# A change to a kernel

A Trainium2 kernel in Tile for eight cores. Each change is traced through the code before it is run; then its result is given, and at the end why.

## The reference

~~~python
import jax, jax.numpy as jnp
from jax import lax
import numpy as np
D_MODEL = 2048
BATCH = 1
SEQ = 256
DEPTH = 1
D_MIX = D_MODEL
D_FOX = D_MIX // 2
D_HGRN = D_MIX - D_FOX
FOX_HEADS = 8
FOX_HEAD_DIM = D_FOX // FOX_HEADS
HGRN_EXPAND = 128
HGRN_HEADS = D_HGRN // HGRN_EXPAND
HGRN_DV = D_HGRN // HGRN_HEADS
D_FF = 5632
CONV_WIDTH = 3
PLE_DIM = 256
Q_BLOCK = 128
CHUNK = 64
EPS = 1e-6
OFF_FOX_K = D_FOX
OFF_FOX_V = 2 * D_FOX
OFF_FOX_F = 3 * D_FOX
OFF_HG_Q = OFF_FOX_F + FOX_HEADS
OFF_HG_F = OFF_HG_Q + D_HGRN
OFF_HG_I = OFF_HG_F + D_HGRN
OFF_HG_G = OFF_HG_I + D_HGRN
N_IN = OFF_HG_G + D_HGRN
kernel_name = 'fox_hgrn2_parallel_hybrid_block'
def rms_norm(x, g):
    xf = x.astype(jnp.float32)
    y = xf * lax.rsqrt(jnp.mean(xf * xf, axis=-1, keepdims=True) + EPS)
    return (y * g.astype(jnp.float32)).astype(x.dtype)
def forgetting_attention(q, k, v, f_logit):
    b, s, h, dh = q.shape
    scale = dh ** -0.5
    c = jnp.cumsum(jax.nn.log_sigmoid(f_logit.astype(jnp.float32)), axis=1).transpose(0, 2, 1)
    qh = q.transpose(0, 2, 1, 3)
    kh = k.transpose(0, 2, 1, 3)
    vh = v.transpose(0, 2, 1, 3)
    outs = []
    for blk in range(s // Q_BLOCK):
        q0 = blk * Q_BLOCK
        q1 = q0 + Q_BLOCK
        logits = jnp.einsum('bhqd,bhkd->bhqk', qh[:, :, q0:q1], kh[:, :, :q1]).astype(jnp.float32) * scale
        logits = logits + c[:, :, q0:q1, None] - c[:, :, None, :q1]
        causal = (q0 + jnp.arange(Q_BLOCK))[:, None] >= jnp.arange(q1)[None, :]
        probs = jax.nn.softmax(jnp.where(causal, logits, -jnp.inf), axis=-1)
        outs.append(jnp.einsum('bhqk,bhkd->bhqd', probs.astype(v.dtype), vh[:, :, :q1]))
    o = jnp.concatenate(outs, axis=2)
    return o.transpose(0, 2, 1, 3).reshape(b, s, h * dh)
def hgrn2_recurrence(q, k, v, log_f):
    b, s, h, dk = q.shape
    dv = v.shape[-1]
    n = s // CHUNK
    def to_chunks(t):
        return t.astype(jnp.float32).reshape(b, n, CHUNK, h, t.shape[-1]).transpose(1, 0, 3, 2, 4)
    tri = jnp.arange(CHUNK)[:, None] >= jnp.arange(CHUNK)[None, :]
    def step(state, xs):
        qc, kc, vc, gc = xs
        cum = jnp.cumsum(gc, axis=2)
        o_inter = jnp.einsum('bhtk,bhkv->bhtv', qc * jnp.exp(cum), state)
        rel = jnp.where(tri[:, :, None], cum[:, :, :, None, :] - cum[:, :, None, :, :], -jnp.inf)
        scores = jnp.einsum('bhtk,bhsk,bhtsk->bhts', qc, kc, jnp.exp(rel))
        o_intra = jnp.einsum('bhts,bhsv->bhtv', scores, vc)
        last = cum[:, :, -1:, :]
        new_state = jnp.exp(last[:, :, 0, :])[..., None] * state + jnp.einsum('bhsk,bhsv->bhkv', kc * jnp.exp(last - cum), vc)
        return new_state, o_inter + o_intra
    state0 = jnp.zeros((b, h, dk, dv), jnp.float32)
    _, o = lax.scan(step, state0, (to_chunks(q), to_chunks(k), to_chunks(v), to_chunks(log_f)))
    return o.transpose(1, 0, 3, 2, 4).reshape(b, s, h, dv).astype(q.dtype)
def hgrn_lower_bounds(w_lb):
    cum = jnp.cumsum(jax.nn.softmax(w_lb.astype(jnp.float32), axis=0), axis=0)
    return cum - cum[0:1]
def token_mixer(h, w_in, b_f, lb, g_o, w_out):
    b, s, _ = h.shape
    z = h @ w_in
    fox_shape = (b, s, FOX_HEADS, FOX_HEAD_DIM)
    q_a = z[..., :OFF_FOX_K].reshape(fox_shape)
    k_a = z[..., OFF_FOX_K:OFF_FOX_V].reshape(fox_shape)
    v_a = z[..., OFF_FOX_V:OFF_FOX_F].reshape(fox_shape)
    f_a = z[..., OFF_FOX_F:OFF_HG_Q] + b_f
    y_fox = forgetting_attention(q_a, k_a, v_a, f_a)
    hg_shape = (b, s, HGRN_HEADS, HGRN_EXPAND)
    hv_shape = (b, s, HGRN_HEADS, HGRN_DV)
    q_b = z[..., OFF_HG_Q:OFF_HG_F]
    f_b = z[..., OFF_HG_F:OFF_HG_I].astype(jnp.float32)
    i_b = z[..., OFF_HG_I:OFF_HG_G]
    g_b = z[..., OFF_HG_G:]
    log_f = jnp.logaddexp(jnp.log(lb), jnp.log1p(-lb) + jax.nn.log_sigmoid(f_b))
    k_b = (1.0 - lb) * jax.nn.sigmoid(-f_b)
    o_b = hgrn2_recurrence(q_b.reshape(hg_shape), k_b.reshape(hg_shape), i_b.reshape(hv_shape), log_f.reshape(hg_shape))
    o_b = rms_norm(o_b, g_o) * jax.nn.silu(g_b.reshape(hv_shape))
    y = jnp.concatenate([y_fox, o_b.reshape(b, s, D_HGRN)], axis=-1)
    return y @ w_out
def conv_ffn(h, w_up, conv_w, conv_b, w_down):
    s = h.shape[1]
    u = h @ w_up
    u_pad = jnp.pad(u, ((0, 0), (CONV_WIDTH - 1, 0), (0, 0)))
    u = sum(conv_w[j] * u_pad[:, j:j + s] for j in range(CONV_WIDTH)) + conv_b
    gate, up = jnp.split(u, 2, axis=-1)
    return (jax.nn.silu(gate) * up) @ w_down
def setup_float32(seed: int = 0) -> dict:
    key = jax.random.key(0)
    ks = jax.random.split(key, 20)
    f32 = jnp.float32
    def nrm(k, shape, fan_in):
        return jax.random.normal(k, shape, f32) * fan_in ** -0.5
    def gain(k, shape):
        return 1.0 + 0.01 * jax.random.normal(k, shape, f32)
    return {
        'x': jax.random.normal(ks[0], (BATCH, SEQ, D_MODEL), f32),
        'p': jax.random.normal(ks[1], (DEPTH, BATCH, SEQ, PLE_DIM), f32),
        'g_mix_pre': gain(ks[2], (DEPTH, D_MODEL)),
        'w_in': nrm(ks[3], (DEPTH, D_MODEL, N_IN), D_MODEL),
        'b_fox_f': jax.random.uniform(ks[4], (DEPTH, FOX_HEADS), f32, minval=1.0, maxval=4.0),
        'w_hgrn_lb': 0.1 * jax.random.normal(ks[5], (DEPTH, D_HGRN), f32),
        'g_hgrn_out': gain(ks[6], (DEPTH, HGRN_DV)),
        'w_out': nrm(ks[7], (DEPTH, D_MIX, D_MODEL), D_MIX),
        'g_mix_post': gain(ks[8], (DEPTH, D_MODEL)),
        'g_ffn_pre': gain(ks[9], (DEPTH, D_MODEL)),
        'w_up': nrm(ks[10], (DEPTH, D_MODEL, 2 * D_FF), D_MODEL),
        'conv_w': nrm(ks[11], (DEPTH, CONV_WIDTH, 2 * D_FF), CONV_WIDTH),
        'conv_b': 0.01 * jax.random.normal(ks[12], (DEPTH, 2 * D_FF), f32),
        'w_down': nrm(ks[13], (DEPTH, D_FF, D_MODEL), D_FF),
        'g_ffn_post': gain(ks[14], (DEPTH, D_MODEL)),
        'g_ple_in': gain(ks[15], (DEPTH, D_MODEL)),
        'w_ple_gate': nrm(ks[16], (DEPTH, D_MODEL, D_MODEL), D_MODEL),
        'w_ple_proj': nrm(ks[17], (DEPTH, PLE_DIM, D_MODEL), PLE_DIM),
        'g_ple_post': gain(ks[18], (DEPTH, D_MODEL)),
    }
def reference_float32(x, p, g_mix_pre, w_in, b_fox_f, w_hgrn_lb, g_hgrn_out, w_out, g_mix_post,
              g_ffn_pre, w_up, conv_w, conv_b, w_down, g_ffn_post,
              g_ple_in, w_ple_gate, w_ple_proj, g_ple_post):
    lbs = hgrn_lower_bounds(w_hgrn_lb)
    h = x
    for i in range(DEPTH):
        mix = token_mixer(rms_norm(h, g_mix_pre[i]), w_in[i], b_fox_f[i], lbs[i], g_hgrn_out[i], w_out[i])
        h = h + rms_norm(mix, g_mix_post[i])
        ff = conv_ffn(rms_norm(h, g_ffn_pre[i]), w_up[i], conv_w[i], conv_b[i], w_down[i])
        h = h + rms_norm(ff, g_ffn_post[i])
        e = p[i] @ w_ple_proj[i]
        gate = jax.nn.sigmoid(rms_norm(h, g_ple_in[i]) @ w_ple_gate[i])
        h = h + rms_norm(e * gate, g_ple_post[i])
    return h
_drawn_inputs = setup_float32
def setup_float32(seed=0):
    import zlib
    import numpy as np
    out = dict(_drawn_inputs(seed))
    spreads = {}
    factors = {'g_mix_pre': 3.495,
     'g_hgrn_out': 34.377,
     'g_mix_post': 35.768,
     'g_ffn_pre': 40.4,
     'conv_b': 41.867,
     'g_ffn_post': 184.293,
     'g_ple_in': 175.018,
     'g_ple_post': 200.0}
    for name, (base, spread) in spreads.items():
        noise = np.random.default_rng([zlib.crc32(name.encode()), seed]).standard_normal(out[name].shape)
        drawn = base * np.exp(spread * noise) if base else spread * noise
        out[name] = __import__('jax').numpy.asarray(drawn.astype(out[name].dtype))
    for name, factor in factors.items():
        out[name] = (out[name] * factor).astype(out[name].dtype)
    return out
def setup_inputs():
    return {k: jnp.asarray(v).astype(jnp.bfloat16) for k, v in setup_float32(0).items()}
def reference(**inputs):
    out = reference_float32(**{k: v.astype(jnp.float32) for k, v in inputs.items()})
    return jax.tree.map(lambda v: v.astype(jnp.bfloat16), out)
~~~

## The kernel

This version passes the check below. Parts that the changes do not touch are left out, as marked.

~~~python
import numpy as np
import concourse.bass as bass
from concourse import mybir
from concourse.libnrt import PhysicalAddress, get_dma_mask_from_physical, logical_to_physical_core_id
ACTF = mybir.ActivationFunctionType
ALU = mybir.AluOpType
AX = mybir.AxisListType
BF = mybir.dt.bfloat16
HF = mybir.dt.float16
F32 = mybir.dt.float32
EPS = 1e-6
D = 2048
G8 = [list(range(8))]
HS = (64, 32, 16, 8, 4, 2, 1)
def input_shard_spec():
    a = ("core_a", "core_b", "hbm")
    c = ("hbm", "core_a", "core_b")
    return {
        "x": (None, None, "hbm"),
        "w_in": (None, "hbm", None),
        "g_mix_pre": (None, "hbm"),
        "w_out": (None, None, c),
# ... lines 23 to 31 left out
def _constants():
# ... lines 33 to 43 left out
        cols.append(same & (s32 % (2 * h) < h) & (t32 % (2 * h) >= h))
    cols.append(s32 == t32)
    cols.append(np.where(s < t, -1e30, 0.0))
    return np.concatenate(cols, axis=1).astype(mybir.dt.np(BF))
def kernel(tc, ins, outs):
    nc = tc.nc
    pid = nc.sync.partition_id()
    E = mybir.EngineType
    with (
        tc.sbuf_pool(name="sb", bufs=1) as sb,
        tc.sbuf_pool(name="wk", bufs=2) as wk,
        tc.psum_pool(name="ps", bufs=1) as pp,
        tc.manual_schedule(engines={E.PE, E.Activation, E.DVE, E.Pool, E.SP}),
    ):
        _body(tc, nc, ins, outs, pid, sb, wk, pp)
def _body(tc, nc, ins, outs, pid, sb, wk, pp):
    act, vec, pool, pe, sp = nc.scalar, nc.vector, nc.gpsimd, nc.tensor, nc.sync
    share = {"fs00": "Yh0", "fs01": "Yf0", "fs10": "Yh1", "fs11": "Yf1", "fr00": "w_k", "fr01": "w_hg",
             "fr10": "w_v", "fr11": "x", "HP0": "w_hf", "HP1": "w_hq", "ZG0": "EK", "ZG1": "EQ", "HB0": "w_q", "HB1": "w_if", "HG": "EB",  "w_mx": "hT",
             "w_g": "w_o", "aT0": "prod", "uc0": "cst", "cb0": "snd0", "cb1": "snd1", "cb2": "snd2",
             "mg_m0": "r_hf", "mg_m1": "r_hq", "h_m0": "gg", "h_m1": "ge", "mg_f0": "r_k", "mg_f1": "r_hg",
             "h_f0": "r_v", "h_f1": "r_if", "t_z0": "gs", "t_z1": "ro", "u_z0": "r_q", "u_z1": "rB", "z0": "zt", "z1": "ab",
             "t_q": "t_hq", "t_k": "t_hq", "t_hg": "t_hq"}
    def S(name, shape, dt=BF):
        return sb.tile(shape, dt, name=name, tag=share.get(name, name))
    def W(name, shape, dt=BF):
        return wk.tile(shape, dt, name=name)
    def P(bank, name, shape, dt=F32):
        return pp.tile(shape, dt, name=name, tag=f"b{bank}")
    def mm(out, lhsT, rhs, start, stop):
        return pe.matmul(out, lhsT, rhs, start=start, stop=stop, skip_group_check=True)
    def after(inst, other):
        tc.add_manual_dep(inst.ins, other.ins.name,
                          mybir.DependencyInfo(mybir.DependencyClass.Sync, mybir.DependencyReason.DATA),
                          reason="placed by hand")
    slot_of = [(j % 4) * 2 + j // 4 for j in range(8)]
    epst = S("epst", [128, 1], F32)
    vec.memset(epst[:], EPS)
    def rsqrt(out, ssum, n):
        act.activation(out, ssum, ACTF.Ln, scale=1.0 / n, bias=epst[:])
        act.activation(out, out, ACTF.Exp, scale=-0.5)
    pair = pid // 2
    x = S("x", [128, 2, 1024])
    xsrc = ins["x"][0].rearrange("(a p) f -> p a f", p=128)
# ... lines 88 to 90 left out
    gv = S("gv", [13, 128])
    sp.dma_start(out=gv[0:8, :], in_=ins["g_mix_pre"][0].rearrange("(k f) -> k f", f=128))
    const = nc.inline_tensor(_constants(), name="mix_consts")
    cst = S("cst", list(const.shape))
    c_seg = cst[:, 0:1024]
    c_pre = cst[:, 1024:1152]
    c_msk = cst[:, 1152:1344]
    c_cau = cst[:, 1344:1472]
    win = ins["w_in"][0].rearrange("(kt p) n -> p kt n", p=128)
    def load_in(name, off, gate=None, n=256):
        t = S(name, [128, 8, n])
        d = sp.dma_start(out=t[:, :, 0:256], in_=win[:, :, bass.ds(pair * 256 + off, 256)])
        if gate is not None:
            after(d, gate)
        return t
    w_hf = load_in("w_hf", 4104)
    w_hq = load_in("w_hq", 3080)
    mine = {e: e.partition_id() % 2 for e in (act, vec)}
    other = {e: (e.partition_id() + 1) % 2 for e in (act, vec)}
# ... lines 110 to 122 left out
    def warm(bank, n):
        pw = P(bank, "pwarm", [128, 256])
        for _ in range(n):
            mm(pw[:], c_one, onec[:], True, True)
    AT = S("AT", [128, 2, 128], HF)
# ... lines 128 to 131 left out
    H = [S(f"H{b}", [128, 8, 256], HF) for b in range(2)]
    fs = [[S(f"fs{b}{p}", [128, 8, 128]) for p in range(2)] for b in range(2)]
    def gather(cc, sem, dst, src):
        inc = cc.remote_dma_broadcast_einops(dst, src, remote_sem=sem, repeat="R p f -> S p R f")
        cc.wait_inc(sem, inc, acquire=[dst])
    names = ("ss", "hf", "hq", "if", "q", "k", "hg", "v")
    width = {"ss": 2, "if": 258}
    recv = {n: S("r_" + n, [128, width.get(n, 256)], F32) for n in names}
    flat = [t[:] for t in Yh + Yf] + [STm[0][:], STm[1][:], H[0][:], H[1][:]] + [recv[n][:] for n in names]
    with tc.collective(replica_groups=G8, shared_outs=flat, sems=len(flat)) as cc:
        def sendbuf(n):
            w = width.get(n, 256)
            return sb.tile([128, w], F32, name="s_" + n, tag=f"snd{names.index(n) % 3}")
        def swap(n, src):
            sem = cc.sems[8 + names.index(n)]
            for arm in tc.SwitchCoreId([mybir.EngineType.Pool], n=128):
                dst = logical_to_physical_core_id(arm.logical ^ 1, arm.node_id_4, trn_type="TRN2")
                pa = PhysicalAddress.from_phys(dst)
                cc.remote_dma(recv[n][:], src[:], remote_sem=sem, pid=pa.pnc, routing_id=pa.rid,
                              dma_engine_mask=get_dma_mask_from_physical(arm.pa.phys, dst))
            cc.wait_inc(sem, 16, acquire=[recv[n][:]])
        ss = S("ss", [128, 2, 2], F32)
        s0 = S("s0", [128, 2], F32)
        rx = S("rx", [128, 2], F32)
        warm(5, 9)
        pg = P(6, "pg", [128, 8], BF)
        pe.transpose(pg[:], gv[0:8, :], ident[0:8, 0:8])
        gT = S("gT", [128, 8], F32)
        hT_ = S("hT", [128, 8, 256], HF)
        hT = [hT_[:, k, :] for k in range(8)]
        ptx = [P(g, f"ptx{g}", [128, 4, 128], BF) for g in range(4)]
        def evac(g):
            a, k0 = g // 2, 4 * (g % 2)
            o = hT_[:, k0 : k0 + 4, 128 * a : 128 * a + 128]
            if g != 1:
                vec.tensor_tensor(o, ptx[g][:], gT[:, k0 : k0 + 4].unsqueeze(2).to_broadcast([128, 4, 128]), ALU.mult)
            else:
                for k in range(4):
                    act.activation(o[:, k, :], ptx[g][:, k, :], ACTF.Copy, scale=gT[:, k0 + k : k0 + k + 1])
        for a in range(2):
            for kt in range(8):
                pe.transpose(ptx[2 * a + kt // 4][:, kt % 4, :], x[:, a, 128 * kt : 128 * kt + 128], ident[:])
        def square(a):
            ja = S(f"ja{a}", [128, 512])
            jv = S(f"jv{a}", [128, 512])
            act.activation(ja[:], x[:, a, 0:512], ACTF.Square, accum_out=ss[:, a, 0:1])
            return vec.scalar_tensor_tensor(jv[:], x[:, a, 512:1024], 1.0, x[:, a, 512:1024], ALU.mult, ALU.mult,
                                            accum_out=ss[:, a, 1:2])
        sq = square(0)
        vec.tensor_copy(gT[:], pg[:])
# ... lines 182 to 186 left out
        sso = sendbuf("ss")
        vec.tensor_tensor(sso[:], ss[:, :, 0], ss[:, :, 1], ALU.add)
        swap("ss", sso)
        w_if = load_in("w_if", 5128, sq, 258)
        def tokmajor(bank, name, w, hook=None):
            ps = P(bank, name, [128, 2, 256])
            for b in range(2):
                if b and hook:
                    hook()
                for kt in range(8):
                    m = mm(ps[:, b, :], hT[kt][:, 128 * b : 128 * b + 128], w[:, kt, 0:256], b == 0 and kt == 0, kt == 7)
            return ps, m
        def featmajor(bank, name, w):
            ps = P(bank, name, [128, 2, 256])
            for h in range(2):
                for kt in range(8):
                    m = mm(ps[:, h, :], w[:, kt, 128 * h : 128 * h + 128], hT[kt], h == 0 and kt == 0, kt == 7)
            return ps, m
        def tok(ps, e, which, b=None):
            c = bass.ds(which[e] * 128, 128)
            return ps[:, :, c] if b is None else ps[:, b, c]
        def send_feat(n, ps):
            o = sendbuf(n)
            act.copy(o[:].unsqueeze(1), ps[:, bass.ds(other[act], 1), :])
            swap(n, o)
        def sum_feat(n, ps):
            t = S(f"t_{n}", [128, 256], F32)
            vec.tensor_tensor(t[:].unsqueeze(1), ps[:, bass.ds(mine[vec], 1), :], recv[n][:].unsqueeze(1), ALU.add)
            return t
# ... lines 216 to 228 left out
        w_q = load_in("w_q", 0, m_hf)
# ... lines 230 to 262 left out
        w_k = load_in("w_k", 1024, m_if)
# ... lines 264 to 277 left out
        EB = S("EB", [128, 2, 8, 128], HF)
# ... lines 279 to 293 left out
        w_v = load_in("w_v", 2048, m_q)
        send_feat("q", ps_q)
        EK = S("EK", [128, 2, 8, 128], HF)
        EQ = S("EQ", [128, 2, 8, 128], HF)
        def products(e, b, c, which=(0, 1)):
            for dst, src, skip in [((EK, kT, 1), (EQ, qT, 0))[i] for i in which]:
                l0 = 1 if c == 0 and b == skip else 4 * c
                l1 = 4 * c + 4
                e.tensor_tensor(dst[:, b, l0:l1, :], EB[:, b, l0:l1, :],
                                src[:, b, :].unsqueeze(1).to_broadcast([128, l1 - l0, 128]), ALU.mult)
# ... lines 304 to 321 left out
        w_o = S("w_o", [128, 16, 256])
        osrc = ins["w_out"][0].rearrange("(kt p) n -> p kt n", p=128)
        def load_o(gate, q):
            d = sp.dma_start(out=w_o[:, 8 * q : 8 * q + 8, :], in_=osrc[:, 8 * q : 8 * q + 8, :])
            after(d, gate)
# ... lines 327 to 361 left out
        prod = S("prod", [128, 2, 192], F32)
# ... lines 363 to 388 left out
        def hook():
            mm(pS[:, 0:128], fq[:, 0:128], fk[:, 0:128], False, True)
            mm(pS[:, 128:384], fq[:, 128:256], fk[:], False, True)
            mm(pO[:, 0, :], iv[:, 0, :], AT[:, 0, :], True, True)
            mm(pO[:, 1, :], iv[:, 0, :], A01[:], False, False)
            mm(pO[:, 1, :], iv[:, 1, :], AT[:, 1, :], False, True)
            pe.transpose(pg2[:], gv[:], ident[0:13, 0:13])
# ... lines 396 to 401 left out
        def softexp(b):
            act.activation(Pr[:, rng[b]], pS[:, rng[b]], ACTF.Exp, bias=nmx[:, b : b + 1], accum_out=sm[:, b : b + 1])
# ... lines 404 to 424 left out
        PT = S("PT", [128, 3, 128], HF)
# ... lines 426 to 445 left out
        warm(3, 14)
        def load(gate, out, in_):
            d = sp.dma_start(out=out, in_=in_)
            after(d, gate)
        w_u = S("w_u", [128, 16, 2, 704])
        usrc = ins["w_up"][0].rearrange("(kt p) n -> p kt n", p=128)
        def load_u(gate, q0, q1):
            for q in range(q0, q1):
                k = 2 * (q // 2)
                load(gate, w_u[:, k : k + 2, q % 2, :], usrc[:, k : k + 2, bass.ds(pid * 704 + 5632 * (q % 2), 704)])
# ... lines 456 to 464 left out
        for half in range(2):
            cols = bass.ds(pid * 704 + 5632 * half, 704)
            load(y_done, cwr[3 * half : 3 * half + 3, :], ins["conv_w"][0][:, cols])
            load(y_done, cwr[6 + half : 7 + half, :], ins["conv_b"][0:1, cols])
        pt = S("pt", [128, 2, 256])
        load(y_done, pt[:], ins["p"][0, 0].rearrange("(a p) f -> p a f", p=128))
        w_pr = S("w_pr", [128, 2, 256])
        load(y_done, w_pr[:], ins["w_ple_proj"][0].rearrange("(k p) n -> p k n", p=128))
        load_u(y_done, 5, 6)
        def stats(b, name, src, gpost, res):
            st = S(f"st_{name}{b}", [128, 3], F32)
            mg = S(f"mg_{name}{b}", [128, 256], F32)
            j1, j2, j3 = (W(f"j{i}", [128, 256]) for i in range(3))
            vec.tensor_tensor(mg[:], src, gpost, ALU.mult)
            act.activation(j1[:], src, ACTF.Square, accum_out=st[:, 0:1])
            vec.scalar_tensor_tensor(j2[:], mg[:], 2.0, res, ALU.mult, ALU.mult, accum_out=st[:, 1:2])
            m = act.activation(j3[:], mg[:], ACTF.Square, accum_out=st[:, 2:3])
            return st, mg, m
        def post_rstd(b, name, ST):
            rd = S(f"rd_{name}{b}", [128, 3], F32)
            r = S(f"r_{name}{b}", [128, 2], F32)
            vec.tensor_reduce(rd[:], ST[:].rearrange("p r f -> p f r"), AX.X, ALU.add)
            rsqrt(r[:, 0:1], rd[:, 0:1], D)
            return rd, r
        def pre_rstd(b, name, rd, r, ssq):
            q = S(f"q_{name}{b}", [128, 1], F32)
            vec.scalar_tensor_tensor(q[:], rd[:, 2:3], r[:, 0:1], rd[:, 1:2], ALU.mult, ALU.add)
            vec.scalar_tensor_tensor(q[:], q[:], r[:, 0:1], ssq, ALU.mult, ALU.add)
            rsqrt(r[:, 1:2], q[:], D)
            return q
        def residual(b, name, mg, r, res, dt=F32):
            h = S(f"h_{name}{b}", [128, 256], dt)
            vec.scalar_tensor_tensor(h[:], mg[:], r[:, 0:1], res, ALU.mult, ALU.add)
            return h
        def featurize(b, name, t, gpre, bank, dt, idn):
            pT = P(bank, f"pT_{name}{b}", [128, 2, 128], dt)
            o = S(f"o_{name}{b}", [128, 2, 128], dt)
            for m in range(2):
                pe.transpose(pT[:, m, :], t[:, 128 * m : 128 * m + 128], idn[:])
            d = vec.tensor_tensor(o[:], pT[:], gpre.unsqueeze(2).to_broadcast([128, 2, 128]), ALU.mult)
            return o, d, pT
        def project(b):
            pM = P(5 + b, f"pM{b}", [128, 256])
            gates = []
            for half, Y in ((1, Yh[b]), (0, Yf[b])):
                for k in range(8):
                    i = mm(pM[:], Y[:, k, :], w_o[:, 8 * half + k, :],
                           half == 1 and k == 0, half == 0 and k == 7)
                gates.append(i)
            st, mg, m = stats(b, "m", pM[:], gp["g_mix_post"][:], xo[:, b, :])
            gather(cc, cc.sems[4 + b], STm[b][:], st[:])
            return mg, m, gates
        def mix_norm(b, mg, rd, r, bank):
            q = pre_rstd(b, "m", rd, r, s0[:, b : b + 1])
            h = residual(b, "m", mg, r, xo[:, b, :])
            hn = S(f"hn{b}", [128, 256], HF)
            vec.tensor_scalar(hn[:], h[:], r[:, 1:2], None, ALU.mult)
            o, d, pT = featurize(b, "m", hn, gT2[:, 0:2], bank, HF, identh)
            gather(cc, cc.sems[6 + b], H[b][:], o[:].rearrange("p m t -> p (m t)"))
            if b == 1:
                vec.tensor_tensor(og[:], pT[:], gT2[:, 2:4].unsqueeze(2).to_broadcast([128, 2, 128]), ALU.mult)
                act.activation(sq1[:], q[:], ACTF.Ln, scale=1.0 / D, bias=epst[:])
                act.activation(sq1[:], sq1[:], ACTF.Exp, scale=0.5)
            return h, q, d
        w_mx = S("w_mx", [128, 16, 128])
        ubank = ((0, 1, 2), (3, 4, 7))
        NS = (4, 4, 3)
        pU = [None, None]
        def up_banks(b):
            pU[b] = [P(ubank[b][i], f"pU{b}{i}", [128, 4, 128]) for i in range(3)]
        def up_mm(b, slot, kt):
            w = w_mx[:, kt, :] if slot == 10 else w_u[:, kt, slot % 2, 128 * (slot // 2) : 128 * (slot // 2) + 128]
            mm(pU[b][slot // 4][:, slot % 4, :], w, H[b][:, slot_of[kt // 2], 128 * (kt % 2) : 128 * (kt % 2) + 128],
               kt == 0 and slot % 4 == 0, kt == 15)
        def up(b, KO, k0=0):
            for kt in range(k0, KO):
                for slot in range(10):
                    up_mm(b, slot, kt)
            for i in range(3):
                for kt in range(KO, 16):
                    for slot in range(4 * i, min(4 * i + 4, 10)):
                        up_mm(b, slot, kt)
            for kt in range(16):
                up_mm(b, 10, kt)
        sq1 = S("sq1", [128, 1], F32)
        og = S("og", [128, 2, 128], HF)
        mg0, m0, g0 = project(0)
        load_u(m0, 6, 9)
        rd0, r0 = post_rstd(0, "m", STm[0])
        mg1, m1, g1 = project(1)
        pcw = P(3, "pcw", [128, 6, 8], BF)
        for j in range(5):
            pe.transpose(pcw[:, j, :], cwr[:, 128 * j : 128 * j + 128], ident[0:8, 0:8])
        pe.transpose(pcw[0:64, 5, :], cwr[:, 640:704], ident[0:8, 0:8])
        pe.transpose(pcw[64:128, 5, :], cwr[:, 640:704], ident[0:8, 0:8])
        ppT = P(4, "ppT", [128, 2, 256], BF)
        for k in range(2):
            for a in range(2):
                pe.transpose(ppT[:, k, 128 * a : 128 * a + 128], pt[:, a, 128 * k : 128 * k + 128], ident[:])
        h1, q1 = [None] * 2, [None] * 2
        warm(1, 10)
        h1[0], q1[0], d0 = mix_norm(0, mg0, rd0, r0, 5)
        load_u(d0, 9, 16)
        pT = S("pT", [128, 2, 256])
# ... lines 569 to 576 left out
        for half in range(2):
            vec.tensor_copy(cwp[:, half, :, 0:3], pcw[:, 0:5, 3 * half : 3 * half + 3])
            vec.tensor_copy(cwp[:, half, :, 3:4], pcw[:, 0:5, 6 + half : 7 + half])
            sl = slice(64 * half, 64 * half + 64)
            vec.tensor_copy(cw[sl, 10, 0:3], pcw[sl, 5, 3 * half : 3 * half + 3])
            vec.tensor_copy(cw[sl, 10, 3:4], pcw[sl, 5, 6 + half : 7 + half])
        warm(1, 8)
        cwh = S("cwh", [128, 11, 1], HF)
        vec.tensor_copy(cwh[:], cw[:, :, 1:2])
        up_banks(0)
        for kt in range(2):
            for slot in range(10):
                up_mm(0, slot, kt)
        h1[1], q1[1], d1 = mix_norm(1, mg1, rd1, r1, 6)
        eh = S("eh", [128, 2, 256], F32)
        act.copy(eh[:], pE[:])
        w_d = S("w_d", [128, 6, D])
        dsrc = ins["w_down"][0]
        for j in range(6):
            n = 64 if j == 5 else 128
            load(d1, w_d[0:n, j, :], dsrc[128 * j : 128 * j + n, :])
        w_g = S("w_g", [128, 16, 256])
        gsrc = ins["w_ple_gate"][0].rearrange("(kt p) n -> p kt n", p=128)
        for q in range(2):
            load(d1, w_g[:, 8 * q : 8 * q + 8, :], gsrc[:, 8 * q : 8 * q + 8, :])
        for n in ("g_ffn_post", "g_ple_post"):
            load(d1, gp[n][:], ins[n][0:1, :].to_broadcast([128, 256]))
        for q in range(8):
            for half in range(2):
                pool.tensor_copy(w_mx[:, 2 * q : 2 * q + 2, 64 * half : 64 * half + 64],
                                 w_u[:, 2 * q : 2 * q + 2, half, 640:704])
    fr = [[S(f"fr{b}{p}", [128, 8, 128]) for p in range(2)] for b in range(2)]
    STf = [S(f"STf{b}", [128, 8, 3], F32) for b in range(2)]
    HP = [S(f"HP{b}", [128, 8, 256]) for b in range(2)]
    STz = [S(f"STz{b}", [128, 8, 1], F32) for b in range(2)]
    ZG = [S(f"ZG{b}", [128, 8, 256]) for b in range(2)]
    HB = [S(f"HB{b}", [128, 8, 256]) for b in range(2)]
    for t in ZG + HB:
        pool.memset(t[:], 0.0)
    HG = S("HG", [128, 8, 256], HF)
    flat = [t[:] for u in (fr[0], fr[1], STf, HP, STz, ZG, HB, [HG]) for t in u]
    with tc.collective(replica_groups=G8, shared_outs=flat, sems=15) as cc:
        hal = S("hal", [128, 11, 2], F32)
        hc = S("hc", [128, 11, 2], F32)
        hm = S("hm", [128, 11], F32)
        aT = [S(f"aT{b}", [128, 6, 128]) for b in range(2)]
        cbs = {}
        def conv_head(b, i, then=None):
            n = NS[i]
            lo = 4 * i
            uc = S(f"uc{(3 * b + i) % 2}", [128, 4, 128], HF)
            cb = S(f"cb{i}", [128, 4, 128], HF)
            c1 = S("c1", [128, 4, 128], HF)
            c0 = S("c0", [128, 4, 128], HF)
            cbs[b, i] = cb
            act.copy(uc[:, 0:n, :], pU[b][i][:, 0:n, :])
            if then:
                then()
            if b == 0:
                pool.tensor_copy(hal[:, lo : lo + n, :], uc[:, 0:n, 126:128])
            for s in range(n):
                w = cw[:, lo + s, :]
                if s % 2 or b == 0:
                    act.activation(cb[:, s, :], uc[:, s, :], ACTF.Identity, scale=w[:, 2:3], bias=w[:, 3:4])
                else:
                    vec.tensor_scalar(cb[:, s, :], uc[:, s, :], w[:, 2:3], w[:, 3:4], ALU.mult, ALU.add)
                if s % 2:
                    act.activation(c0[:, s, :], uc[:, s, :], ACTF.Copy, scale=w[:, 0:1])
                else:
                    vec.tensor_scalar(c0[:, s, :], uc[:, s, :], w[:, 0:1], None, ALU.mult)
            vec.tensor_tensor(c1[:, 0:n, :], uc[:, 0:n, :], cwh[:, lo : lo + n, :].to_broadcast([128, n, 128]), ALU.mult)
            vec.tensor_tensor(cb[:, 0:n, 1:128], cb[:, 0:n, 1:128], c1[:, 0:n, 0:127], ALU.add)
            vec.tensor_tensor(cb[:, 0:n, 2:128], cb[:, 0:n, 2:128], c0[:, 0:n, 0:126], ALU.add)
            if b == 1:
                vec.tensor_tensor(cb[:, 0:n, 0:2], cb[:, 0:n, 0:2], hc[:, lo : lo + n, :], ALU.add)
        def conv_tail(b, i):
            cb = cbs[b, i]
            sg = W("sg", [128, 2, 128], HF)
            act.activation(sg[:], cb[:, 0 : 3 : 2, :], ACTF.Silu)
            if i == 2:
                um = W("um", [64, 128], HF)
                vec.tensor_copy(um[:], cb[64:128, 2, :])
                vec.tensor_tensor(aT[b][:, 4, :], sg[:, 0, :], cb[:, 1, :], ALU.mult)
                vec.tensor_tensor(aT[b][0:64, 5, :], sg[0:64, 1, :], um[:], ALU.mult)
            else:
                vec.tensor_tensor(aT[b][:, 2 * i : 2 * i + 2, :], sg[:], cb[:, 1:4:2, :], ALU.mult)
# ... lines 663 to 672 left out
        pool.tensor_tensor(hm[:], hal[:, :, 0], cw[:, :, 0], ALU.mult)
        pool.tensor_tensor(hc[:, :, 0], hc[:, :, 0], hm[:], ALU.add)
        pool.tensor_tensor(hc[:, :, 1], hal[:, :, 1], cw[:, :, 0], ALU.mult)
        up(1, 0)
        dbank = ((0, 1, 2, 5), (3, 4, 7, 6))
        def down(b, c):
            pd = P(dbank[b][c], f"pd{b}{c}", [128, 8, 64])
            for j in range(6):
                np_ = 64 if j == 5 else 128
                mm(pd[:].rearrange("p r f -> p (r f)"), aT[b][0:np_, j, :],
                   w_d[0:np_, j, :].rearrange("p (r q f) -> p q r f", r=8, q=4)[:, c], j == 0, j == 5)
            return pd
        def evacuate(b, c, pd, e):
            c2 = 64 * (c % 2)
            (act.copy if e is act else vec.tensor_copy)(
                fs[b][c // 2][:, :, c2 : c2 + 64].rearrange("p (k h) f -> p h k f", h=2),
                pd[:].rearrange("p (h k) f -> p h k f", h=2))
            if c % 2:
                p = c // 2
                sem = cc.sems[2 * b + p]
                inc = cc.remote_dma_broadcast_einops(fr[b][p][:], fs[b][p][:], remote_sem=sem,
                                                     rearrange="R P S F -> S P R F")
                cc.wait_inc(sem, inc, acquire=[fr[b][p][:]])
        def reduced(b, pF=None, pieces=(0, 1)):
            pF = pF or P(dbank[b][0], f"pF{b}", [128, 256])
            for p in pieces:
                for r in range(8):
                    mm(pF[:, 128 * p : 128 * p + 128], ident[:], fr[b][p][:, r, :], p == 0 and r == 0, r == 7)
            return pF
        def ff_stats(b, pF):
            st, mg, _ = stats(b, "f", pF[:], gp["g_ffn_post"][:], h1[b][:])
            gather(cc, cc.sems[4 + b], STf[b][:], st[:])
            return mg
        def ple_rows(b, mg):
            rd, r = post_rstd(b, "f", STf[b])
            hb = residual(b, "fb", mg, r, h1[b][:], BF)
            pre_rstd(b, "f", rd, r, q1[b][:])
            return hb, r
        def ple_turn(b, hb):
            pT = P(dbank[b][1], f"pT_f{b}", [128, 2, 128], BF)
            for m in range(2):
                pe.transpose(pT[:, m, :], hb[:, 128 * m : 128 * m + 128], ident[:])
            return pT
        def ple_send(b, pT, mg, r):
            o = S(f"o_f{b}", [128, 2, 128], BF)
            vec.tensor_tensor(o[:], pT[:], gT2[:, 2:4].unsqueeze(2).to_broadcast([128, 2, 128]), ALU.mult)
            gather(cc, cc.sems[6 + b], HP[b][:], o[:].rearrange("p m t -> p (m t)"))
            return residual(b, "f", mg, r, h1[b][:], BF)
        def ple_mm(pG, X, k0=0, k1=16):
            for kt in range(k0, k1):
                mm(pG[:], X[:, slot_of[kt // 2], 128 * (kt % 2) : 128 * (kt % 2) + 128], w_g[:, kt, :], kt == 0, kt == 15)
        eg = S("eg", [128, 2, 256], F32)
        def gated(b, t, e):
            z = S(f"z{b}", [128, 256], F32)
            zg = S(f"zg{b}", [128, 256])
            jz = W("j0", [128, 256])
            st = S(f"st_z{b}", [128, 1], F32)
            vec.tensor_tensor(z[:], t[:], eh[:, b, :], ALU.mult)
            if e is act:
                act.activation(jz[:], z[:], ACTF.Square, accum_out=st[:])
            else:
                vec.scalar_tensor_tensor(jz[:], z[:], 1.0, z[:], ALU.mult, ALU.mult, accum_out=st[:])
            vec.tensor_tensor(zg[:], t[:], eg[:, b, :], ALU.mult)
            to_first(cc.sems[10 + b], ZG[b], zg)
            gather(cc, cc.sems[8 + b], STz[b][:], st[:])
        def to_first(sem, dst, src):
            for arm in tc.SwitchCoreId([mybir.EngineType.Pool], n=128):
                rank = arm.logical % 8
                first = logical_to_physical_core_id(arm.logical - rank, arm.node_id_4, trn_type="TRN2")
                pa = PhysicalAddress.from_phys(first)
                cc.remote_dma(dst[:, (rank % 2) * 4 + rank // 2, :], src[:], remote_sem=sem, pid=pa.pnc, routing_id=pa.rid,
                              dma_engine_mask=get_dma_mask_from_physical(arm.pa.phys, first))
        def at_first(*pairs):
            for arm in tc.SwitchCoreId([mybir.EngineType.Pool], n=128):
                if arm.logical % 8 == 0:
                    peers = [logical_to_physical_core_id(arm.logical + r, arm.node_id_4, trn_type="TRN2") for r in range(8)]
                    n = sum(bin(get_dma_mask_from_physical(p, peers[0])).count("1") for p in peers)
                    for sem, dst in pairs:
                        cc.wait_inc(sem, n, acquire=[dst[:]])
        def final_rstd(b):
            rd = S(f"rd_z{b}", [128, 1], F32)
            r = S(f"r_z{b}", [128, 1], F32)
            vec.tensor_reduce(rd[:], STz[b][:].rearrange("p r f -> p f r"), AX.X, ALU.add)
            rsqrt(r[:], rd[:], D)
            return r
        def finish(b, r):
            zs = [ZG[b][:, 4 * h : 4 * h + 4, :].rearrange("p k f -> p (k f)") for h in range(2)]
            hs = [HB[b][:, 4 * h : 4 * h + 4, :].rearrange("p k f -> p (k f)") for h in range(2)]
            act.activation(zs[1], zs[1], ACTF.Copy, scale=r[:])
            vec.tensor_scalar(zs[0], zs[0], r[:], None, ALU.mult)
            for h in range(2):
                vec.tensor_tensor(zs[h], zs[h], hs[h], ALU.add)
                sp.dma_start(out=outs[0][0][128 * b : 128 * b + 128, 1024 * h : 1024 * h + 1024], in_=zs[h])
        gather(cc, cc.sems[12], HG[:], og[:].rearrange("p m t -> p (m t)"))
        conv_head(1, 0)
        conv_head(1, 1)
        conv_tail(1, 0)
        pdA = [down(0, c) for c in range(4)]
        conv_head(1, 2, lambda: evacuate(0, 0, pdA[0], act))
        conv_tail(1, 1)
        evacuate(0, 1, pdA[1], act)
        conv_tail(1, 2)
        evacuate(0, 2, pdA[2], vec)
        evacuate(0, 3, pdA[3], act)
        act.preload_act_table_set("natural_log_exp_and_others")
        pdB = [down(1, 0)]
        pF0 = reduced(0)
        pdB += [down(1, 1)]
        evacuate(1, 0, pdB[0], act)
        mgA = ff_stats(0, pF0)
        evacuate(1, 1, pdB[1], vec)
        pdB += [down(1, 2)]
        rdA, rA = post_rstd(0, "f", STf[0])
        hbA = residual(0, "fb", mgA, rA, h1[0][:], BF)
        pTA = ple_turn(0, hbA)
        pdB += [down(1, 3)]
        evacuate(1, 2, pdB[2], vec)
        pre_rstd(0, "f", rdA, rA, q1[0][:])
        h2A = ple_send(0, pTA, mgA, rA)
        to_first(cc.sems[13], HB[0], h2A)
        vec.tensor_tensor(eg[:], eh[:], gp["g_ple_post"][:].unsqueeze(1).to_broadcast([128, 2, 256]), ALU.mult)
        evacuate(1, 3, pdB[3], act)
        pF1 = P(dbank[1][0], "pF1", [128, 256])
        reduced(1, pF1, (0,))
        pGA = P(7, "pG0", [128, 256])
        ple_mm(pGA, HP[0], 0, 5)
        reduced(1, pF1, (1,))
        ple_mm(pGA, HP[0], 5, 10)
        mgB = ff_stats(1, pF1)
        pTB = P(4, "pT_f1", [128, 2, 128])
        for m in range(2):
            pe.transpose(pTB[:, m, :], mgB[:, 128 * m : 128 * m + 128], identf[:])
        ple_mm(pGA, HP[0], 10, 16)
        oB = S("o_f1", [128, 2, 128])
        vec.tensor_tensor(oB[:], pTB[:], gT2[:, 2:4].unsqueeze(2).to_broadcast([128, 2, 128]), ALU.mult)
        gather(cc, cc.sems[7], HP[1][:], oB[:].rearrange("p m t -> p (m t)"))
        tA = S("t_z0", [128, 256], F32)
        uA = S("u_z0", [128, 256], F32)
        vec.tensor_scalar(uA[:], pGA[:], rA[:, 1:2], None, ALU.mult)
        act.activation(tA[:], uA[:], ACTF.Abs)
        act.activation(tA[:], tA[:], ACTF.Exp, scale=-1.0)
        rdB = S("rd_f1", [128, 3], F32)
        rB_ = S("r_f1", [128, 2], F32)
        vec.tensor_reduce(rdB[:], STf[1][:].rearrange("p r f -> p f r"), AX.X, ALU.add)
        act.activation(tA[:], tA[:], ACTF.Ln, bias=1.0)
        rsqrt(rB_[:, 0:1], rdB[:, 0:1], D)
        vec.scalar_tensor_tensor(tA[:], uA[:], 0.0, tA[:], ALU.min, ALU.subtract)
        act.activation(tA[:], tA[:], ACTF.Exp)
        pGh = P(5, "pGh", [128, 256])
        ple_mm(pGh, HG)
        pre_rstd(1, "f", rdB, rB_, q1[1][:])
        h2B = residual(1, "f", mgB, rB_, h1[1][:], BF)
        gated(0, tA, vec)
        Gh = S("Gh", [128, 256], F32)
        act.activation(Gh[:], pGh[:], ACTF.Copy, scale=sq1[:])
        to_first(cc.sems[14], HB[1], h2B)
        act.preload_act_table_set("sigmoid_and_others")
        pGB = P(6, "pG1", [128, 256])
        ple_mm(pGB, HP[1])
        tB = S("t_z1", [128, 256], F32)
        vec.scalar_tensor_tensor(tB[:], pGB[:], rB_[:, 0:1], Gh[:], ALU.mult, ALU.add)
        act.activation(tB[:], tB[:], ACTF.Sigmoid, scale=rB_[:, 1:2])
        gated(1, tB, act)
        act.preload_act_table_set("natural_log_exp_and_others")
        at_first((cc.sems[13], HB[0]), (cc.sems[10], ZG[0]), (cc.sems[14], HB[1]), (cc.sems[11], ZG[1]))
        rzA = final_rstd(0)
        finish(0, rzA)
        rzB = final_rstd(1)
        finish(1, rzB)
~~~

## The check

Each version is built for the chip and then run in the instruction-level simulator with its race detector on. The run must end, and the outputs must be finite and agree with the reference within bounds. A version can fail by a data race, a semaphore race, a deadlock, NaN or inf, wrong values, a read of memory that it has not written, or a refusal by the build. The simulator fills memory that was never written with NaN and refuses most reads of bytes that still belong to an earlier tile. Tile gives a tile its slot at its first write; tiles of one tag take their slots in the order in which the code first writes them, while other ready work may be reordered; a deadlock over slots is found when the kernel is built.

## Change 1, to the kernel above

~~~diff
--- before.py
+++ after.py
@@ -59,8 +59,8 @@
 def _body(tc, nc, ins, outs, pid, sb, wk, pp):
     act, vec, pool, pe, sp = nc.scalar, nc.vector, nc.gpsimd, nc.tensor, nc.sync
     share = {"fs00": "Yh0", "fs01": "Yf0", "fs10": "Yh1", "fs11": "Yf1", "fr00": "w_k", "fr01": "w_hg",
-             "fr10": "w_v", "fr11": "x", "HP0": "w_hf", "HP1": "w_hq", "ZG0": "EK", "ZG1": "EQ", "HB0": "w_q", "HB1": "w_if", "HG": "EB",  "w_mx": "hT",
-             "w_g": "w_o", "aT0": "prod", "uc0": "cst", "cb0": "snd0", "cb1": "snd1", "cb2": "snd2",
+             "fr10": "w_v", "fr11": "x", "HP0": "w_hf", "HP1": "w_hq", "O0": "w_k", "O1": "w_v", "w_g0": "EK", "w_g1": "EQ", "Q0": "w_o", "Q10": "w_q", "eg": "w_u", "Q11": "w_if", "HG": "EB",  "w_mx": "hT",
+             "aT0": "prod", "uc0": "cst", "cb0": "snd0", "cb1": "snd1", "cb2": "snd2",
              "mg_m0": "r_hf", "mg_m1": "r_hq", "h_m0": "gg", "h_m1": "ge", "mg_f0": "r_k", "mg_f1": "r_hg",
              "h_f0": "r_v", "h_f1": "r_if", "t_z0": "gs", "t_z1": "ro", "u_z0": "r_q", "u_z1": "rB", "z0": "zt", "z1": "ab",
              "t_q": "t_hq", "t_k": "t_hq", "t_hg": "t_hq"}
@@ -595,10 +595,10 @@
         for j in range(6):
             n = 64 if j == 5 else 128
             load(d1, w_d[0:n, j, :], dsrc[128 * j : 128 * j + n, :])
-        w_g = S("w_g", [128, 16, 256])
+        w_g = [S(f"w_g{q}", [128, 8, 256]) for q in range(2)]
         gsrc = ins["w_ple_gate"][0].rearrange("(kt p) n -> p kt n", p=128)
         for q in range(2):
-            load(d1, w_g[:, 8 * q : 8 * q + 8, :], gsrc[:, 8 * q : 8 * q + 8, :])
+            load(d1, w_g[q][:], gsrc[:, 8 * q : 8 * q + 8, :])
         for n in ("g_ffn_post", "g_ple_post"):
             load(d1, gp[n][:], ins[n][0:1, :].to_broadcast([128, 256]))
         for q in range(8):
@@ -608,19 +608,19 @@
     fr = [[S(f"fr{b}{p}", [128, 8, 128]) for p in range(2)] for b in range(2)]
     STf = [S(f"STf{b}", [128, 8, 3], F32) for b in range(2)]
     HP = [S(f"HP{b}", [128, 8, 256]) for b in range(2)]
-    STz = [S(f"STz{b}", [128, 8, 1], F32) for b in range(2)]
-    ZG = [S(f"ZG{b}", [128, 8, 256]) for b in range(2)]
-    HB = [S(f"HB{b}", [128, 8, 256]) for b in range(2)]
-    for t in ZG + HB:
+    Q0 = S("Q0", [128, 8, 514])
+    Q = [[Q0[:, 0:4, :], Q0[:, 4:8, :]], [S(f"Q1{h}", [128, 4, 514])[:] for h in range(2)]]
+    for t in [Q0] + Q[1]:
         pool.memset(t[:], 0.0)
     HG = S("HG", [128, 8, 256], HF)
-    flat = [t[:] for u in (fr[0], fr[1], STf, HP, STz, ZG, HB, [HG]) for t in u]
-    with tc.collective(replica_groups=G8, shared_outs=flat, sems=15) as cc:
+    flat = [t[:] for u in (fr[0], fr[1], STf, HP, [Q0] + Q[1], [HG]) for t in u]
+    with tc.collective(replica_groups=G8, shared_outs=flat, sems=11) as cc:
         hal = S("hal", [128, 11, 2], F32)
         hc = S("hc", [128, 11, 2], F32)
         hm = S("hm", [128, 11], F32)
         aT = [S(f"aT{b}", [128, 6, 128]) for b in range(2)]
         cbs = {}
+        pk = [S(f"pk{b}", [128, 514]) for b in range(2)]
         def conv_head(b, i, then=None):
             n = NS[i]
             lo = 4 * i
@@ -713,34 +713,34 @@
             for m in range(2):
                 pe.transpose(pT[:, m, :], hb[:, 128 * m : 128 * m + 128], ident[:])
             return pT
+        def residual2(b, mg, r):
+            vec.scalar_tensor_tensor(pk[b][:, 256:512], mg[:], r[:, 0:1], h1[b][:], ALU.mult, ALU.add)
         def ple_send(b, pT, mg, r):
             o = S(f"o_f{b}", [128, 2, 128], BF)
             vec.tensor_tensor(o[:], pT[:], gT2[:, 2:4].unsqueeze(2).to_broadcast([128, 2, 128]), ALU.mult)
             gather(cc, cc.sems[6 + b], HP[b][:], o[:].rearrange("p m t -> p (m t)"))
-            return residual(b, "f", mg, r, h1[b][:], BF)
+            residual2(b, mg, r)
         def ple_mm(pG, X, k0=0, k1=16):
             for kt in range(k0, k1):
-                mm(pG[:], X[:, slot_of[kt // 2], 128 * (kt % 2) : 128 * (kt % 2) + 128], w_g[:, kt, :], kt == 0, kt == 15)
+                mm(pG[:], X[:, slot_of[kt // 2], 128 * (kt % 2) : 128 * (kt % 2) + 128], w_g[kt // 8][:, kt % 8, :], kt == 0, kt == 15)
         eg = S("eg", [128, 2, 256], F32)
         def gated(b, t, e):
             z = S(f"z{b}", [128, 256], F32)
-            zg = S(f"zg{b}", [128, 256])
             jz = W("j0", [128, 256])
-            st = S(f"st_z{b}", [128, 1], F32)
+            st = pk[b][:, 512:514].bitcast(F32)
             vec.tensor_tensor(z[:], t[:], eh[:, b, :], ALU.mult)
             if e is act:
-                act.activation(jz[:], z[:], ACTF.Square, accum_out=st[:])
+                act.activation(jz[:], z[:], ACTF.Square, accum_out=st)
             else:
-                vec.scalar_tensor_tensor(jz[:], z[:], 1.0, z[:], ALU.mult, ALU.mult, accum_out=st[:])
-            vec.tensor_tensor(zg[:], t[:], eg[:, b, :], ALU.mult)
-            to_first(cc.sems[10 + b], ZG[b], zg)
-            gather(cc, cc.sems[8 + b], STz[b][:], st[:])
+                vec.scalar_tensor_tensor(jz[:], z[:], 1.0, z[:], ALU.mult, ALU.mult, accum_out=st)
+            vec.tensor_tensor(pk[b][:, 0:256], t[:], eg[:, b, :], ALU.mult)
+            to_first(cc.sems[8 + b], Q[b], pk[b])
         def to_first(sem, dst, src):
             for arm in tc.SwitchCoreId([mybir.EngineType.Pool], n=128):
                 rank = arm.logical % 8
                 first = logical_to_physical_core_id(arm.logical - rank, arm.node_id_4, trn_type="TRN2")
                 pa = PhysicalAddress.from_phys(first)
-                cc.remote_dma(dst[:, (rank % 2) * 4 + rank // 2, :], src[:], remote_sem=sem, pid=pa.pnc, routing_id=pa.rid,
+                cc.remote_dma(dst[rank % 2][:, rank // 2, :], src[:], remote_sem=sem, pid=pa.pnc, routing_id=pa.rid,
                               dma_engine_mask=get_dma_mask_from_physical(arm.pa.phys, first))
         def at_first(*pairs):
             for arm in tc.SwitchCoreId([mybir.EngineType.Pool], n=128):
@@ -748,22 +748,24 @@
                     peers = [logical_to_physical_core_id(arm.logical + r, arm.node_id_4, trn_type="TRN2") for r in range(8)]
                     n = sum(bin(get_dma_mask_from_physical(p, peers[0])).count("1") for p in peers)
                     for sem, dst in pairs:
-                        cc.wait_inc(sem, n, acquire=[dst[:]])
-        def final_rstd(b):
-            rd = S(f"rd_z{b}", [128, 1], F32)
+                        cc.wait_inc(sem, n, acquire=dst)
+        def finish(b):
+            at_first((cc.sems[8 + b], Q[b]))
+            rd = S(f"rd_z{b}", [128, 2], F32)
             r = S(f"r_z{b}", [128, 1], F32)
-            vec.tensor_reduce(rd[:], STz[b][:].rearrange("p r f -> p f r"), AX.X, ALU.add)
-            rsqrt(r[:], rd[:], D)
-            return r
-        def finish(b, r):
-            zs = [ZG[b][:, 4 * h : 4 * h + 4, :].rearrange("p k f -> p (k f)") for h in range(2)]
-            hs = [HB[b][:, 4 * h : 4 * h + 4, :].rearrange("p k f -> p (k f)") for h in range(2)]
-            act.activation(zs[1], zs[1], ACTF.Copy, scale=r[:])
-            vec.tensor_scalar(zs[0], zs[0], r[:], None, ALU.mult)
             for h in range(2):
-                vec.tensor_tensor(zs[h], zs[h], hs[h], ALU.add)
-                sp.dma_start(out=outs[0][0][128 * b : 128 * b + 128, 1024 * h : 1024 * h + 1024], in_=zs[h])
-        gather(cc, cc.sems[12], HG[:], og[:].rearrange("p m t -> p (m t)"))
+                vec.tensor_reduce(rd[:, h : h + 1], Q[b][h][:, :, 512:514].bitcast(F32).rearrange("p r f -> p f r"), AX.X, ALU.add)
+            vec.tensor_tensor(rd[:, 0:1], rd[:, 0:1], rd[:, 1:2], ALU.add)
+            rsqrt(r[:], rd[:, 0:1], D)
+            o = S(f"O{b}", [128, 8, 256])
+            act.activation(o[:, 4:8, :], Q[b][1][:, :, 0:256], ACTF.Copy, scale=r[:])
+            vec.tensor_scalar(o[:, 0:4, :], Q[b][0][:, :, 0:256], r[:], None, ALU.mult)
+            for h in range(2):
+                sl = slice(4 * h, 4 * h + 4)
+                vec.tensor_tensor(o[:, sl, :], o[:, sl, :], Q[b][h][:, :, 256:512], ALU.add)
+                sp.dma_start(out=outs[0][0][128 * b : 128 * b + 128, 1024 * h : 1024 * h + 1024],
+                             in_=o[:, sl, :].rearrange("p k f -> p (k f)"))
+        gather(cc, cc.sems[10], HG[:], og[:].rearrange("p m t -> p (m t)"))
         conv_head(1, 0)
         conv_head(1, 1)
         conv_tail(1, 0)
@@ -788,8 +790,7 @@
         pdB += [down(1, 3)]
         evacuate(1, 2, pdB[2], vec)
         pre_rstd(0, "f", rdA, rA, q1[0][:])
-        h2A = ple_send(0, pTA, mgA, rA)
-        to_first(cc.sems[13], HB[0], h2A)
+        ple_send(0, pTA, mgA, rA)
         vec.tensor_tensor(eg[:], eh[:], gp["g_ple_post"][:].unsqueeze(1).to_broadcast([128, 2, 256]), ALU.mult)
         evacuate(1, 3, pdB[3], act)
         pF1 = P(dbank[1][0], "pF1", [128, 256])
@@ -821,11 +822,10 @@
         pGh = P(5, "pGh", [128, 256])
         ple_mm(pGh, HG)
         pre_rstd(1, "f", rdB, rB_, q1[1][:])
-        h2B = residual(1, "f", mgB, rB_, h1[1][:], BF)
+        residual2(1, mgB, rB_)
         gated(0, tA, vec)
         Gh = S("Gh", [128, 256], F32)
         act.activation(Gh[:], pGh[:], ACTF.Copy, scale=sq1[:])
-        to_first(cc.sems[14], HB[1], h2B)
         act.preload_act_table_set("sigmoid_and_others")
         pGB = P(6, "pG1", [128, 256])
         ple_mm(pGB, HP[1])
@@ -834,8 +834,5 @@
         act.activation(tB[:], tB[:], ACTF.Sigmoid, scale=rB_[:, 1:2])
         gated(1, tB, act)
         act.preload_act_table_set("natural_log_exp_and_others")
-        at_first((cc.sems[13], HB[0]), (cc.sems[10], ZG[0]), (cc.sems[14], HB[1]), (cc.sems[11], ZG[1]))
-        rzA = final_rstd(0)
-        finish(0, rzA)
-        rzB = final_rstd(1)
-        finish(1, rzB)
+        finish(0)
+        finish(1)
~~~

### Trace

1. The hunks, in order.
- Share table: `ZG*`, `HB*` and `w_g` leave. `O0`/`O1` join tags `w_k`/`w_v`, `w_g0`/`w_g1` join `EK`/`EQ`, `Q0` joins `w_o`, `Q10`/`Q11` join `w_q`/`w_if`, and `eg` joins `w_u`.
- Weights: `w_g` becomes two tiles [128,8,256].
- Shared outputs: `Q0` [128,8,514] and two `Q1h` [128,4,514] replace `STz`, `ZG`, `HB`; `sems=15` becomes 11; `pk0`, `pk1` [128,514] appear.
- `residual2`, `ple_mm`, `gated`, `to_first`, `at_first`, `finish` change indices and sems 8, 9. `HG` moves from sem 12 to 10.
- Call sites: the two `to_first` calls for `HB` go, `final_rstd` goes, and `finish(b)` contains its own `at_first`.

2. Slot sizes. `w_o` [128,16,256] bf16 is 8192 bytes per partition; `Q0` is 8·514·2 = 8224, so that tag grows by 32. `w_q` is 4096 and `Q10` 4·514·2 = 4112. `w_if` is 8·258·2 = 4128, enough for 4112. `EK` is 2·8·128·2 = 4096, equal to `w_g0`. `w_k` is 4096, equal to `O0`. `pk` adds two 1028-byte tiles. Against that, `eg` gives back 2048, `zg0`/`zg1` 1024, and `STz0`/`STz1` 64. The total falls, so space is not a question.

3. Does `w_g0` overwrite `EK` while it is read? The first write is `load(d1, w_g[q][:], ...)`, and `d1` comes from `mix_norm(1, ...)`. That depends on `project(1)`, which uses gathered mixer output computed with `EK` and `EQ`. The exact matmuls reading `EK` are left out, but they precede these lines in program order and the slot change waits for their release. No later printed line reads `EK` or `EQ`. SP therefore waits only on work already ahead of it.

4. Does the memset of `Q0` hit live `w_o`? The readers of `w_o` are `mm(pM[:], Y[:, k, :], w_o[...])` in `project(0)` and `project(1)`, both earlier than `pool.memset(t[:], 0.0)`. Pool's preceding work is the `w_mx` copies, which need `w_u` loads issued with gate `d0`. Nothing in `project` waits for this Pool memset, so there is no cycle.

5. Is all of `Q` written before it is read on each core? `for t in [Q0] + Q[1]` covers `Q0` whole, and the entries of `Q[1]` are whole-tile views. `Q[0]` is two views of `Q0`, slots 0:4 and 4:8. A core with rank not 0 receives nothing and reads zeros: the sum is 0, `rsqrt` gives (1e-6)^-0.5 = 1000, and 0·1000 + 0 = 0, finite. On rank 0 the remote rows replace the zeros.

6. Row placement. Rank 0 writes `dst[0][:, 0, :]`; rank 3 writes `dst[1][:, 1, :]`; rank 7 writes `dst[1][:, 3, :]`. The old slot was (rank % 2)·4 + rank // 2, giving 0, 5, 7. In `finish`, half h goes to `o[:, 4h:4h+4, :]` and output column 1024h, so rank 3 lands at 1024 + 256 = 1280 in both versions. The `w_g[kt // 8][:, kt % 8, :]` index gives kt 0 → (0,0), 7 → (0,7), 8 → (1,0), 15 → (1,7), matching the loads.

7. Who writes `pk[b]` before it is sent? Columns 256:512 come from `residual2`: for b = 0 inside `ple_send`, for b = 1 before `gated(0, tA, vec)`. Columns 512:514 come from `accum_out=st`; columns 0:256 from the `t·eg` product. All three precede `to_first(cc.sems[8 + b], Q[b], pk[b])`, and together they cover 514 columns. `eg` is written before either `gated` call, and `eh` long before.

8. Alignment of the fp32 view. In `pk` the byte offset is 1024; in `Q` slot k it is 1028k + 1024, a multiple of 4 (k = 3: 4108). `Q0[:, 4:8, :]` adds 4112, also a multiple of 4. The Trainium skill's SBUF page requires an operand to start at a multiple of its element size, so this is legal. The strided view has step 514 bf16 = 257 fp32 and shape [128,4,1]; rearranged it is [128,1,4], reduced into `rd[:, h : h + 1]`. Two halves of four ranks are then added, giving the same eight-term sum as before up to fp32 order.

9. Does the bitcast hide a NaN? The lower half of an fp32 sum, seen as bf16, can be a NaN pattern. The only printed instruction that carries those bytes as bf16 is the remote DMA, a copy with equal dtypes at both ends. The arithmetic reads `Q` columns 0:256 and 256:512 as bf16 and 512:514 only as fp32. Whether a finiteness check looks at a copy's payload is not shown, so it stays a residual risk rather than a finding.

10. Semaphores. Uses are 0–3 (`2 * b + p`), 4–5 (statistics), 6–7 (`HP`), 8–9 (packets), 10 (`HG`): eleven, indices 0..10. The old fifteen were all accounted for by printed lines, so the left-out lines 663 to 672 need none. Each of 8 and 9 receives one `remote_dma` per rank, and `at_first` sums the mask bits of the eight peers, as it did for each old pair. No other increment touches them. Only rank 0 waits, and only rank 0 receives.

11. Order of the waits on Pool: `to_first` on 8, `to_first` on 9, then `at_first` on 8 in `finish(0)`, then on 9 in `finish(1)`. Every core sends both packets before rank 0 waits, and no sender depends on `finish` of another core. `acquire=dst` passes a list of two views that together cover every byte `finish(b)` reads.

12. Removed waits. `STz` had `gather` on 8 and 9 with its own acquire; its reader `final_rstd` is gone too. `HB` and `ZG` waits on 10, 11, 13, 14 leave together with their sends. No reader is left without its wait.

13. `O0` over `fr00` inside the same collective: can a shared output be released before the collective ends? `reduced(0)` is the last reader of `fr00`, after `wait_inc` has counted all its arrivals. The first collective already puts `mg_m0` on `r_hf`, which is in its `flat`, while that context is open. This shows such a slot can turn over there. For `fr10`, `reduced(1, ...)` over both pieces ends before `pGB` work, ahead of `O1`.

14. `eg` over `w_u`: last readers are the `w_mx` copies and `up(1, 0)`. Vector reaches the `eg` write after `conv_head(1, 2)`, which consumed `pU[1][2]`. `o` is written by ScalarE (4:8) and VectorE (0:4), disjoint; the adds use `o` after both, and the output DMA follows each add. Operands are SBUF and start at partition 0.

15. Weighing. No certain fault came out of the steps. The riskiest new access is the packed fp32 statistic inside a bf16 packet; it closes on `pk[b][:, 512:514].bitcast(F32)` paired with `Q[b][h][:, :, 512:514].bitcast(F32)` at 4-byte offsets after `at_first((cc.sems[8 + b], Q[b]))`. Residual doubts are NaN patterns in a copied payload and builder handling of sub-views. The forecast is a pass.

Verdict before the run: it passes the check (chance of passing: 72 in 100).

### Result

The version produced NaN or inf.

~~~text
concourse.bass_interp.WorkerFailure: Worker process crashed during simulation: 2 (exit code 1), 5 (exit code 1), 6 (exit code 1), 8 (exit code 1)
Worker 2 raised bass_rust.NonfiniteError: pk0_1949 has 1 nan elements, 0.0015199416342412452%
(The other workers' errors are in this exception's `raised`, and on stderr.)
~~~

## Trying a fix

Step 9 left this open as a residual risk. One bad element in 128·514 = 65792 is the printed 0.00152%: a low half of the fp32 sum in `pk0` read as bf16. The packet must be declared fp32, its values written and read through bf16 views.

~~~diff
--- before.py
+++ after.py
@@ -609,6 +609,6 @@
     STf = [S(f"STf{b}", [128, 8, 3], F32) for b in range(2)]
     HP = [S(f"HP{b}", [128, 8, 256]) for b in range(2)]
-    Q0 = S("Q0", [128, 8, 514])
-    Q = [[Q0[:, 0:4, :], Q0[:, 4:8, :]], [S(f"Q1{h}", [128, 4, 514])[:] for h in range(2)]]
+    Q0 = S("Q0", [128, 8, 257], F32)
+    Q = [[Q0[:, 0:4, :], Q0[:, 4:8, :]], [S(f"Q1{h}", [128, 4, 257], F32)[:] for h in range(2)]]
     for t in [Q0] + Q[1]:
         pool.memset(t[:], 0.0)
@@ -621,5 +621,5 @@
         aT = [S(f"aT{b}", [128, 6, 128]) for b in range(2)]
         cbs = {}
-        pk = [S(f"pk{b}", [128, 514]) for b in range(2)]
+        pk = [S(f"pk{b}", [128, 257], F32) for b in range(2)]
         def conv_head(b, i, then=None):
             n = NS[i]
@@ -715,5 +715,5 @@
             return pT
         def residual2(b, mg, r):
-            vec.scalar_tensor_tensor(pk[b][:, 256:512], mg[:], r[:, 0:1], h1[b][:], ALU.mult, ALU.add)
+            vec.scalar_tensor_tensor(pk[b][:, 128:256].bitcast(BF), mg[:], r[:, 0:1], h1[b][:], ALU.mult, ALU.add)
         def ple_send(b, pT, mg, r):
             o = S(f"o_f{b}", [128, 2, 128], BF)
@@ -728,5 +728,5 @@
             z = S(f"z{b}", [128, 256], F32)
             jz = W("j0", [128, 256])
-            st = pk[b][:, 512:514].bitcast(F32)
+            st = pk[b][:, 256:257]
             vec.tensor_tensor(z[:], t[:], eh[:, b, :], ALU.mult)
             if e is act:
@@ -734,5 +734,5 @@
             else:
                 vec.scalar_tensor_tensor(jz[:], z[:], 1.0, z[:], ALU.mult, ALU.mult, accum_out=st)
-            vec.tensor_tensor(pk[b][:, 0:256], t[:], eg[:, b, :], ALU.mult)
+            vec.tensor_tensor(pk[b][:, 0:128].bitcast(BF), t[:], eg[:, b, :], ALU.mult)
             to_first(cc.sems[8 + b], Q[b], pk[b])
         def to_first(sem, dst, src):
@@ -755,13 +755,13 @@
             r = S(f"r_z{b}", [128, 1], F32)
             for h in range(2):
-                vec.tensor_reduce(rd[:, h : h + 1], Q[b][h][:, :, 512:514].bitcast(F32).rearrange("p r f -> p f r"), AX.X, ALU.add)
+                vec.tensor_reduce(rd[:, h : h + 1], Q[b][h][:, :, 256:257].rearrange("p r f -> p f r"), AX.X, ALU.add)
             vec.tensor_tensor(rd[:, 0:1], rd[:, 0:1], rd[:, 1:2], ALU.add)
             rsqrt(r[:], rd[:, 0:1], D)
             o = S(f"O{b}", [128, 8, 256])
-            act.activation(o[:, 4:8, :], Q[b][1][:, :, 0:256], ACTF.Copy, scale=r[:])
-            vec.tensor_scalar(o[:, 0:4, :], Q[b][0][:, :, 0:256], r[:], None, ALU.mult)
+            act.activation(o[:, 4:8, :], Q[b][1][:, :, 0:128].bitcast(BF), ACTF.Copy, scale=r[:])
+            vec.tensor_scalar(o[:, 0:4, :], Q[b][0][:, :, 0:128].bitcast(BF), r[:], None, ALU.mult)
             for h in range(2):
                 sl = slice(4 * h, 4 * h + 4)
-                vec.tensor_tensor(o[:, sl, :], o[:, sl, :], Q[b][h][:, :, 256:512], ALU.add)
+                vec.tensor_tensor(o[:, sl, :], o[:, sl, :], Q[b][h][:, :, 128:256].bitcast(BF), ALU.add)
                 sp.dma_start(out=outs[0][0][128 * b : 128 * b + 128, 1024 * h : 1024 * h + 1024],
                              in_=o[:, sl, :].rearrange("p k f -> p (k f)"))
~~~

As fp32, the statistic is its own finite value, and a word of two bf16 values is NaN or inf only if its upper bf16 value is. Byte layout, slot sizes and counts stay the same. The new risks are `bitcast(BF)` on sliced fp32 views, which doubles the last dimension, and a later fault in `finish`, which the first run may never have reached. A pass is likely. Chance of passing: 77 in 100.

The patched version passed the check.

The passing run confirms that no check objects to the fp32 declaration or the `bitcast(BF)` views, with bytes, sends and counts as before. The hunks were not tested singly, and the patched version was not run on a chip. It only quiets the check and gives up nothing of the change. "The packet must be declared fp32" is too strong: sending the sum from its own fp32 tile, as before the change, would also serve.

## Why change 1 failed

The finiteness check judges the elements that an instruction or a DMA reads in the dtype of the view through which it reads them. The remote DMA reads the packet as `src[:]`, with no bitcast, so `pk0` was judged in its declared bf16, which the message's count and the repair fit. In bf16, an all-ones exponent with a nonzero mantissa is NaN: 254 of 65536 patterns. Before the change, `S(f"st_z{b}", [128, 1], F32)` held the sum, and its own `gather` sent it to the fp32 `STz`.

On a chip nothing would be harmed: the DMA moves the bytes and `finish` reads that word as fp32, so only the checker objects.

The trace in hindsight. Step 9 reached the cause and then let it go: "Whether a finiteness check looks at a copy's payload is not shown, so it stays a residual risk rather than a finding." It never estimated how often the pattern occurs. With 128 words on each of eight cores and 254 bad patterns in 65536, about four hits among the `pk0` tiles alone were to be expected, if the low bits are roughly uniform. That made a failure near certain once the check reads the payload as bf16.

Step 11 is wrong on "Order of the waits on Pool": `wait_inc` only declares an expected count by default, and this core's later accesses to the buffers in `acquire=dst` wait for it. Its finding that no sender depends on another core's `finish` still stands. Step 10's "Only rank 0 waits" is not exact either: `finish` reads `Q[b]` after the arms of `at_first` join, so its reads wait for the largest count over the arms on every core, and the join pads the cores that announced none up to it; no harm follows.

To carry over. When a packet mixes fp32 and bf16 in one tile, check what the fp32 word's low half looks like in the dtype of each view through which it is read, the send's included, and estimate the NaN odds; declaring the tile fp32 and bitcasting the finite bf16 part avoids the false pattern.
